# Rescheduling of the layer-0 mixer tail: convolution scratch, spatial-gate PSUM banks, and the order of the first output-projection granules across PE, ACT and DVE

A Trainium2 kernel in raw Bass, reviewed for correctness before it was run.

## The reference

~~~python
import jax, jax.numpy as jnp
from jax import lax
import numpy as np
D_MODEL = 1024
BATCH = 1
SEQ = 256
DEPTH = 2
CHUNK = 64
PLE_DIM = 256
EPS = 1e-6
N_EVEN = (DEPTH + 1) // 2
N_ODD = DEPTH // 2
MIX_WIDTH = D_MODEL
A_HEADS = 8
A_HEAD_DIM = MIX_WIDTH // 2 // A_HEADS
A_WIDTH = A_HEADS * A_HEAD_DIM
GMLP_BLOCK = 128
B_WIDTH = MIX_WIDTH - A_WIDTH
CONV_W = 3
AB_IN = 2 * A_WIDTH + 3 * B_WIDTH
C_HEAD_DIM = 128
C_HEADS = D_MODEL // C_HEAD_DIM
C_WIDTH = C_HEADS * C_HEAD_DIM
D_FF = ((8 * D_MODEL // 3 + 127) // 128) * 128
N_EXPERTS = 8
TOP_K = 2
E_FF = 7 * D_MODEL // 2
kernel_name = "hybrid_gmlp_shortconv_hgrn2_moe_trunk"
def rms_norm(x, g):
    xf = x.astype(jnp.float32)
    y = xf * lax.rsqrt(jnp.mean(xf * xf, axis=-1, keepdims=True) + EPS)
    return (y * g.astype(jnp.float32)).astype(x.dtype)
def layer_norm(x, g, b):
    xf = x.astype(jnp.float32)
    mu = jnp.mean(xf, axis=-1, keepdims=True)
    xc = xf - mu
    y = xc * lax.rsqrt(jnp.mean(xc * xc, axis=-1, keepdims=True) + EPS)
    return (y * g.astype(jnp.float32) + b.astype(jnp.float32)).astype(x.dtype)
def swiglu(h, w_gu, w_down):
    gate, up = jnp.split(h @ w_gu, 2, axis=-1)
    return (jax.nn.silu(gate) * up) @ w_down
def gmlp_spatial_gate(u, v, ln_g, ln_b, w_s, b_s):
    bsz, s, _ = u.shape
    nb = s // GMLP_BLOCK
    v = v.reshape(bsz, s, A_HEADS, A_HEAD_DIM)
    v = layer_norm(v, ln_g.reshape(A_HEADS, A_HEAD_DIM), ln_b.reshape(A_HEADS, A_HEAD_DIM))
    v = v.reshape(bsz, nb, GMLP_BLOCK, A_HEADS, A_HEAD_DIM)
    chunk_id = jnp.arange(GMLP_BLOCK) // CHUNK
    mask = chunk_id[None, :] <= chunk_id[:, None]
    w = jnp.where(mask[None], w_s, 0)
    f = jnp.einsum('hij,bnjhd->bnihd', w, v) + b_s.T[:, :, None]
    return u * f.reshape(bsz, s, A_WIDTH)
def causal_depthwise_conv(x, w):
    return lax.conv_general_dilated(
        x, w[:, None, :], window_strides=(1,), padding=[(CONV_W - 1, 0)],
        dimension_numbers=('NWC', 'WIO', 'NWC'), feature_group_count=x.shape[-1])
def mixer_ab(h, w_in, a_ln_g, a_ln_b, a_ws, a_bs, b_conv, w_out):
    z = h @ w_in
    u, v, xb, cg, bg = jnp.split(
        z, [A_WIDTH, 2 * A_WIDTH, 2 * A_WIDTH + B_WIDTH, 2 * A_WIDTH + 2 * B_WIDTH], axis=-1)
    ya = gmlp_spatial_gate(jax.nn.gelu(u), jax.nn.gelu(v), a_ln_g, a_ln_b, a_ws, a_bs)
    yb = bg * causal_depthwise_conv(cg * xb, b_conv)
    return jnp.concatenate([ya, yb], axis=-1) @ w_out
def hgrn2(h, w_in, lb, o_norm_g, w_out):
    bsz, s, _ = h.shape
    n = s // CHUNK
    q, f, i, g = jnp.split(h @ w_in, 4, axis=-1)
    forget = lb + (1.0 - lb) * jax.nn.sigmoid(f.astype(jnp.float32))
    log_f = jnp.log(forget)
    k = 1.0 - forget
    q = jax.nn.silu(q.astype(jnp.float32))
    i = i.astype(jnp.float32)
    def to_chunks(t):
        return t.reshape(bsz, n, CHUNK, C_HEADS, C_HEAD_DIM).transpose(1, 0, 3, 2, 4)
    causal = jnp.tril(jnp.ones((CHUNK, CHUNK), dtype=bool))
    def step(state, inp):
        qc, kc, ic, lfc = inp
        b = jnp.cumsum(lfc, axis=2)
        o_inter = jnp.einsum('bhtk,bhkv->bhtv', qc * jnp.exp(b), state)
        diff = b[:, :, :, None, :] - b[:, :, None, :, :]
        decay = jnp.exp(jnp.where(causal[:, :, None], diff, -jnp.inf))
        attn = jnp.einsum('bhtk,bhsk,bhtsk->bhts', qc, kc, decay)
        o = o_inter + jnp.einsum('bhts,bhsv->bhtv', attn, ic)
        b_last = b[:, :, -1:, :]
        k_dec = kc * jnp.exp(b_last - b)
        new_state = jnp.exp(b_last[:, :, 0, :])[..., None] * state + \
            jnp.einsum('bhsk,bhsv->bhkv', k_dec, ic)
        return new_state, o
    state0 = jnp.zeros((bsz, C_HEADS, C_HEAD_DIM, C_HEAD_DIM), jnp.float32)
    _, o = lax.scan(step, state0, (to_chunks(q), to_chunks(k), to_chunks(i), to_chunks(log_f)))
    o = o.transpose(1, 0, 3, 2, 4).reshape(bsz, s, C_HEADS, C_HEAD_DIM).astype(h.dtype)
    o = rms_norm(o, o_norm_g.reshape(C_HEADS, C_HEAD_DIM)).reshape(bsz, s, C_WIDTH)
    return (o * jax.nn.silu(g)) @ w_out
def moe_swiglu(h, w_router, b_router, w_gu, w_down):
    logits = (h @ w_router).astype(jnp.float32) + b_router.astype(jnp.float32)
    top_logit, top_idx = lax.top_k(logits, TOP_K)
    top_w = jax.nn.softmax(top_logit, axis=-1)
    gates = jnp.sum(jax.nn.one_hot(top_idx, N_EXPERTS, dtype=jnp.float32) * top_w[..., None], axis=-2)
    gates = gates.astype(h.dtype)
    out = jnp.zeros_like(h)
    for e in range(N_EXPERTS):
        out = out + gates[..., e:e + 1] * swiglu(h, w_gu[e], w_down[e])
    return out
def setup_inputs(seed: int = 0) -> dict:
    key = jax.random.key(seed)
    ks = iter(jax.random.split(key, 32))
    f32 = jnp.float32
    def nrm(shape, scale):
        return jax.random.normal(next(ks), shape, f32) * scale
    return {
        "x": nrm((BATCH, SEQ, D_MODEL), 1.0),
        "p": nrm((DEPTH, BATCH, SEQ, PLE_DIM), 1.0),
        "norm_g": 1.0 + nrm((DEPTH, 4, D_MODEL), 0.1),
        "w_in_ab": nrm((N_EVEN, D_MODEL, AB_IN), D_MODEL ** -0.5),
        "a_ln_g": 1.0 + nrm((N_EVEN, A_WIDTH), 0.1),
        "a_ln_b": nrm((N_EVEN, A_WIDTH), 0.1),
        "a_ws": nrm((N_EVEN, A_HEADS, GMLP_BLOCK, GMLP_BLOCK), GMLP_BLOCK ** -0.5),
        "a_bs": 1.0 + nrm((N_EVEN, A_HEADS, GMLP_BLOCK), 0.1),
        "b_conv": nrm((N_EVEN, CONV_W, B_WIDTH), CONV_W ** -0.5),
        "w_out_ab": nrm((N_EVEN, MIX_WIDTH, D_MODEL), MIX_WIDTH ** -0.5),
        "ffn_w_gu": nrm((N_EVEN, D_MODEL, 2 * D_FF), D_MODEL ** -0.5),
        "ffn_w_down": nrm((N_EVEN, D_FF, D_MODEL), D_FF ** -0.5),
        "w_in_c": nrm((N_ODD, D_MODEL, 4 * C_WIDTH), D_MODEL ** -0.5),
        "lb_param": nrm((DEPTH, C_WIDTH), 0.5),
        "c_onorm_g": 1.0 + nrm((N_ODD, C_WIDTH), 0.1),
        "w_out_c": nrm((N_ODD, C_WIDTH, D_MODEL), C_WIDTH ** -0.5),
        "w_router": nrm((N_ODD, D_MODEL, N_EXPERTS), D_MODEL ** -0.5),
        "b_router": nrm((N_ODD, N_EXPERTS), 0.01),
        "e_w_gu": nrm((N_ODD, N_EXPERTS, D_MODEL, 2 * E_FF), D_MODEL ** -0.5),
        "e_w_down": nrm((N_ODD, N_EXPERTS, E_FF, D_MODEL), E_FF ** -0.5),
        "ple_w_proj": nrm((DEPTH, PLE_DIM, D_MODEL), PLE_DIM ** -0.5),
        "ple_w_gate": nrm((DEPTH, D_MODEL, D_MODEL), D_MODEL ** -0.5),
    }
def reference(x, p, norm_g, w_in_ab, a_ln_g, a_ln_b, a_ws, a_bs, b_conv, w_out_ab,
              ffn_w_gu, ffn_w_down, w_in_c, lb_param, c_onorm_g, w_out_c,
              w_router, b_router, e_w_gu, e_w_down, ple_w_proj, ple_w_gate):
    sm = jax.nn.softmax(lb_param.astype(jnp.float32), axis=0)
    lower_bounds = jnp.cumsum(sm, axis=0) - sm[0:1]
    for layer in range(DEPTH):
        j = layer // 2
        hn = rms_norm(x, norm_g[layer, 0])
        if layer % 2 == 0:
            mix = mixer_ab(hn, w_in_ab[j], a_ln_g[j], a_ln_b[j], a_ws[j], a_bs[j],
                           b_conv[j], w_out_ab[j])
        else:
            mix = hgrn2(hn, w_in_c[j], lower_bounds[layer], c_onorm_g[j], w_out_c[j])
        x = x + rms_norm(mix, norm_g[layer, 1])
        hn = rms_norm(x, norm_g[layer, 2])
        if layer % 2 == 0:
            ffn = swiglu(hn, ffn_w_gu[j], ffn_w_down[j])
        else:
            ffn = moe_swiglu(hn, w_router[j], b_router[j], e_w_gu[j], e_w_down[j])
        x = x + rms_norm(ffn, norm_g[layer, 3])
        gate = jax.nn.sigmoid(x @ ple_w_gate[layer])
        x = x + gate * (p[layer] @ ple_w_proj[layer])
    return x
_drawn_inputs = setup_inputs
def setup_inputs(seed=0):
    import zlib
    import numpy as np
    out = dict(_drawn_inputs(seed))
    spreads = {}
    factors = {}
    for name, (base, spread) in spreads.items():
        noise = np.random.default_rng([zlib.crc32(name.encode()), seed]).standard_normal(out[name].shape)
        drawn = base * np.exp(spread * noise) if base else spread * noise
        out[name] = __import__('jax').numpy.asarray(drawn.astype(out[name].dtype))
    for name, factor in factors.items():
        out[name] = (out[name] * factor).astype(out[name].dtype)
    return out
~~~

## The kernel before

This version passed the check below.

Parts that the change does not touch are left out, as marked.

~~~python
from contextlib import ExitStack
import concourse.bass as bass
from concourse import mybir
ALU = mybir.AluOpType
ACT = mybir.ActivationFunctionType
AXX = mybir.AxisListType.X
F32 = mybir.dt.float32
F32R = mybir.dt.float32r
BF16 = mybir.dt.bfloat16
I32 = mybir.dt.int32
U8 = mybir.dt.uint8
P = 128
RING = 6
RAW = 3
GW = 2048
HW = GW // 2
N = 512
EPS = 1e-6
V_N00, V_N02, V_N10, V_N12, V_LB0, V_LB1, V_ABS, V_CONV, V_COLS = 0, 8, 16, 24, 32, 40, 48, 56, 68
def trunk(nc, x_d, pT_d, columns_d, norm_g, w_in_ab, a_ln_g, a_ln_b, wsT_d, w_out_ab, ffn_w_gu,
          ffn_w_down, w_in_c, c_onorm_g, w_out_c, w_router, b_router, e_w_gu, e_w_down,
          ple_w_proj, ple_w_gate, out_d):
    _, SEQ, D = x_d.shape
    T = SEQ // P
    KT = D // P
    HK = KT // 2
    FF = ffn_w_down.shape[1]
    FB = FF // 256
    E = e_w_down.shape[1]
    EF = e_w_down.shape[2]
    EU = EF // N
    ITEM = 6 * EU
    XTRA = T * P * 2 // (P + 1)
    ITEMS = E + XTRA
    HEADS, HD = 8, 128
    AH, AD = wsT_d.shape[1], a_ln_g.shape[1] // wsT_d.shape[1]
    AW = AH * AD
    G_AB = 0
    G_OUT = G_AB + 2 * 5
    G_FFN = G_OUT + 4
    G_PLE0 = G_FFN + 3 * FB
    G_INC = G_PLE0 + 5
    G_OUTC = G_INC + 16
    G_MOE = G_OUTC + 4
    assert G_MOE % RING == 0 and ITEM % RING == 0 and G_MOE % RAW == 0
    with ExitStack() as ctx:
        def sb(name, shape, dt=F32):
            return ctx.enter_context(nc.sbuf_tensor(name, shape, dt))
        def sem(name):
            return ctx.enter_context(nc.semaphore(name))
# ... lines 51 to 54 left out
        xn = sb("xn", [P, T, D])
        xT_hi = sb("xT_hi", [P, KT, SEQ], F32R)
        xT_lo = sb("xT_lo", [P, KT, SEQ], F32R)
        gain = sb("gain", [P, D])
        hT_hi = sb("hT_hi", [P, N], F32R)
        hT_lo = sb("hT_lo", [P, N], F32R)
        SC = sb("SC", [P, 9 * 1024 + 8])
        ident = sb("ident", [P, P])
        ones = sb("ones", [P, P])
        before = sb("before", [P, P])
        iota_c = sb("iota_c", [P, P])
        seg = sb("seg", [P, 7, P], U8)
        zeros = sb("zeros", [P, N], BF16)
        junk = sb("junk", [P, T * D], BF16)
        vcol = sb("vcol", [P, V_COLS])
        wr_hi = sb("wr_hi", [P, KT, E], F32R)
        wr_lo = sb("wr_lo", [P, KT, E], F32R)
        br = sb("br", [P, E])
        ss = sb("ss", [P, 8])
        nr = sb("nr", [P, 3, 16])
        lbc = sb("lbc", [P, 4, HEADS])
        rt = sb("rt", [P, 384])
        tab = sb("tab", [P, 2, T, ITEMS + 2])
        selT = sb("selT", [P, T, P], F32R)
        cur = sb("cur", [P, 2, T])
        itab = sb("itab", [1, 8], I32)
        PS = ctx.enter_context(nc.psum_tensor("PS", [P, 8, N], F32))
        def area(k, n=1):
            return SC[:, 1024 * k:1024 * (k + n)]
        wr = SC[:, 1024:1024 + KT * E].rearrange("p (k e) -> p k e", k=KT)
        av = area(0).rearrange("p (t n) -> p t n", t=T)
        xb = area(1).rearrange("p (t n) -> p t n", t=T)
        bg = area(2).rearrange("p (t n) -> p t n", t=T)
        wsT = area(4).rearrange("p (h i) -> p h i", h=AH)
        lng = SC[:, 5 * 1024:5 * 1024 + AW]
        lnb = SC[:, 5 * 1024 + AW:6 * 1024]
        vc = area(6).rearrange("p (t n) -> p t n", t=T)
        sq = area(7).rearrange("p (t n) -> p t n", t=T)
        cT = SC[:, 8 * 1024:8 * 1024 + HK * (SEQ + 2)].rearrange("p (k s) -> p k s", k=HK)
        conv = area(6).rearrange("p (k s) -> p k s", k=HK)
        ybT = area(7).rearrange("p (k s) -> p k s", k=HK)
        uu = xn[:, 0, :].rearrange("p (t n) -> p t n", t=T)
        ya = xn[:, 1, :].rearrange("p (t n) -> p t n", t=T)
        yg = (area(5).rearrange("p (c n) -> p c n", c=2), area(8).rearrange("p (c n) -> p c n", c=2))
        sg = junk[:, :].bitcast(F32)[:, 0:N]
        hh = junk[:, :].bitcast(F32)[:, N:2 * N]
        pT_in = SC[:, 4 * 1024 + 512:5 * 1024]
        pgate = area(6, 2).rearrange("p (t c n) -> p t c n", t=T, c=2)
        qT = area(0, 2).rearrange("p (h s) -> p h s", h=HEADS)
        kT = area(2, 2).rearrange("p (h s) -> p h s", h=HEADS)
        attn = area(4, 2).rearrange("p (h t n) -> p h t n", h=HEADS, t=T)
        attx = area(6).rearrange("p (h n) -> p h n", h=HEADS)
        iv = area(7, 2).rearrange("p (t n) -> p t n", t=T)
        f_nat = area(4, 2).rearrange("p (t n) -> p t n", t=T)
        q_nat = area(7, 2).rearrange("p (t n) -> p t n", t=T)
        fT = xn[:, :, :].rearrange("p t n -> p (t n)").rearrange("p (h s) -> p h s", h=HEADS)
        tot = area(6)
        oo = area(0, 2).rearrange("p (t n) -> p t n", t=T)
        osq = area(2, 2)
        gg = xn
        acc = area(0, 2).rearrange("p (t n) -> p t n", t=T)
        ye_hi, ye_lo = xT_hi[:, :, P:2 * P], xT_lo[:, :, P:2 * P]
        sel = SC[:, 4 * 1024:4 * 1024 + T * P].rearrange("p (t c) -> p t c", t=T)
        x_full = [sem(f"x_full{t}") for t in range(T)]
        raw_full = [(sem(f"raw_full{i}a"), sem(f"raw_full{i}b")) for i in range(RING)]
        hi_done, lo_done, used = sem("hi_done"), sem("lo_done"), sem("used")
        gain_full, gain_free = sem("gain_full"), sem("gain_free")
        columns_full, router_full, ws_full, ln_full, p_full = (
            sem("columns_full"), sem("router_full"), sem("ws_full"), sem("ln_full"), sem("p_full"))
        consts, seg_in = sem("consts"), sem("seg_in")
# ... lines 125 to 130 left out
        v_gelu, vn_ready, xb_ready, c_ready, bg_ready, u_ready = (
            sem("v_gelu"), sem("vn_ready"), sem("xb_ready"), sem("c_ready"), sem("bg_ready"), sem("u_ready"))
        cT_psum, cT_ready, bgT_psum, yb_ready, gm_done, ya_ready = (
            sem("cT_psum"), sem("cT_ready"), sem("bgT_psum"), sem("yb_ready"), sem("gm_done"), sem("ya_ready"))
        yT_psum, ybT_ready, yb_act, ya_act, yaT_ready = sem("yT_psum"), sem("ybT_ready"), sem("yb_act"), sem("ya_act"), sem("yaT_ready")
        y_tile0 = sem("y_tile0")
        silu_done, h_ready, cur_step = sem("silu_done"), sem("h_ready"), sem("cur_step")
# ... lines 138 to 153 left out
        stored = sem("stored")
        more_raw = [area(k, 2) for k in (2, 5, 7)]
        def raw_slot(g):
            return g % RAW if g < G_MOE else g % RING
# ... lines 158 to 166 left out
        def _(sp):
            def load(g, src, turns=0, first=False):
                back = RAW if g < G_MOE or first else RING
                for s in range(2):
                    part = slice(s * HW, (s + 1) * HW)
                    if g >= RAW:
                        sp.wait_ge(lo_done, turns * 2 * RING + (2 * (g - back) + s + 1))
                    sp.dma_start(raw_part(g, s), src[:, part]).then_inc(raw_full[raw_slot(g)][s], 16)
            for t in range(T):
                sp.dma_start(x[:, t, :], x_d[0, t * P:(t + 1) * P, :]).then_inc(x_full[t], 16)
# ... lines 177 to 211 left out
            dn = e_w_down[0].rearrange("e f n -> e (f n)")
            def unit_gu(g, e, u, turns, first=False):
                for q in range(4):
                    if first and q == RAW:
                        sp.wait_ge(o_ready, T)
                    src = e_w_gu[bass.ds(e, 1), bass.ds(u * 4 + q, 1), :, :]
                    load(g + q, src.rearrange("e g p n -> p (e g n)"), turns, first and q < RAW)
            def unit_down(g, e, u, turns):
# ... lines 220 to 250 left out
        def _(pool):
            count = [0]
            def step(ins):
                count[0] += 1
                ins.then_inc(pool_step, 1)
                pool.wait_ge(pool_step, count[0])
            step(pool.memset(ident[:, :], 0.0))
            step(pool.affine_select(out=ident[:, :], in_=ident[:, :], compare_op=ALU.not_equal, fill=1.0, base=0,
                                    pattern=[[-1, P]], channel_multiplier=1))
            step(pool.memset(ones[:, :], 1.0))
# ... lines 261 to 285 left out
        def _(pe):
            def split_matmul(out, a_hi, a_lo, b_hi, b_lo, start, stop):
                pe.matmul(out, a_hi, b_hi, start=start, stop=False, skip_group_check=True)
                pe.matmul(out, a_lo, b_hi, start=False, stop=False, skip_group_check=True)
                return pe.matmul(out, a_hi, b_lo, start=False, stop=stop, skip_group_check=True)
            banks_of = ((0, 1), (2, 3), (4, 5), (6, 7), (4, 6), (5, 7))
            OUT = 4
            def part(g, s, t, pair, h, first, last):
                for j in (2 * s, 2 * s + 1):
                    r = slice(j * N, (j + 1) * N)
                    tok = slice(t * P, (t + 1) * P)
                    m = split_matmul(PS[:, banks_of[pair][t], :], xT_hi[:, HK * h + j, tok], xT_lo[:, HK * h + j, tok],
                                     w_hi[:, g % RING, r], w_lo[:, g % RING, r],
                                     first and j == 0, last and j == HK - 1)
                return m
            def half_granule(g, pair, h, first, last, turns=0):
                for s in range(2):
                    pe.wait_ge(lo_done, turns * 2 * RING + (2 * g + s + 1))
                    for t in range(T):
                        m = part(g, s, t, pair, h, first, last)
                    m.then_inc(used, 1)
            def tile_by_tile(granules, ready, turn=(), closing=False, turns=0):
                for t in range(T):
                    if ready is not None:
# ... lines 310 to 319 left out
                    if t == 0 and closing:
                        m.then_inc(y_tile0, 1)
            def turn_x(src, t):
                for b in range(2):
                    for j in range(HK):
                        kt = HK * b + j
                        m = pe.transpose(PS[:, 4 + 2 * t + b, j * P:(j + 1) * P], src[:, t, kt * P:(kt + 1) * P],
                                         ident[:, :])
                    m.then_inc(xT_psum, 1)
            def turn_xn(n, t):
                pe.wait_ge(xn_ready, T * n + t + 1)
                turn_x(xn, t)
            pe.wait_ge(consts, 1)
            turn_xn(0, 0)
            tile_by_tile([(G_AB + k, k // 2, k % 2, k % 2 == 0, k % 2 == 1) for k in range(4)], 0,
                         [lambda: turn_xn(0, 1)])
            for n in range(2, 4):
                for h in range(2):
                    half_granule(G_AB + 2 * n + h, n, h, h == 0, h == 1)
            pe.wait_ge(c_ready, 1)
            for k in range(HK):
                for t in range(T):
                    c = (k % 2) * SEQ + t * P
                    m = pe.transpose(PS[:, 2 + k // 2, c:c + P], xb[:, t, k * P:(k + 1) * P], ident[:, :])
            m.then_inc(cT_psum, 1)
            pe.wait_ge(v_gelu, 1)
            for h in range(2):
                half_granule(G_AB + 8 + h, 0, h, h == 0, h == 1)
            pe.wait_ge(bg_ready, 1)
            for k in range(HK):
                for t in range(T):
                    c = (k % 2) * SEQ + t * P
                    m = pe.transpose(PS[:, 4 + k // 2, c:c + P], bg[:, t, k * P:(k + 1) * P], ident[:, :])
            m.then_inc(bgT_psum, 1)
            pe.wait_ge(s_wsE, 1)
            pe.wait_ge(vn_ready, 1)
            for h in range(AH):
                o = PS[:, 6 + h // 4, (h % 4) * P:(h % 4 + 1) * P].rearrange("p (t d) -> p t d", t=T)
                m = pe.matmul(o, wsT[:, h, :], vc[:, :, h * AD:(h + 1) * AD], start=True, stop=True,
                              skip_group_check=True)
            m.then_inc(gm_done, 1)
            pe.wait_ge(ya_ready, 1)
            pe.wait_ge(cT_ready, 1)
            for k in range(HK):
                for t in range(T):
                    c = (k % 2) * SEQ + t * P
                    m = pe.transpose(PS[:, 2 + k // 2, c:c + P], ya[:, t, k * P:(k + 1) * P], ident[:, :])
            m.then_inc(yT_psum, 1)
            pe.wait_ge(yb_ready, 1)
            for c in range(2):
                half_granule(G_OUT + c, OUT + c, 1, True, False)
            pe.wait_ge(yaT_ready, 1)
            tile_by_tile([(G_OUT + 2 + c, OUT + c, 0, False, True) for c in range(2)], None, closing=True)
            def clear(banks):
                for b in banks:
                    pe.matmul(PS[:, b, :], zeros[:, 0:P], zeros[:, :], start=True, stop=False, skip_group_check=True)
            def ffn_gu(g, turns=0):
                half_granule(g, 0, 0, True, False, turns)
                half_granule(g + 1, 0, 1, False, True, turns)
            def ffn_turn(n):
                pe.wait_ge(h_ready, n)
                hv = hh.rearrange("p (t q r) -> p t r q", t=T, r=2)
                for r in range(2):
                    for t in range(T):
                        c = (r * T + t) * P
                        m = pe.transpose(PS[:, 2, c:c + P], hv[:, t, r, :], ident[:, :])
                m.then_inc(hT_psum, 1)
            def ffn_down(g, n, turns=0):
                pe.wait_ge(hT_ready, n)
                for r in range(2):
                    pe.wait_ge(lo_done, turns * 2 * RING + (2 * g + r + 1))
                    for c in range(2):
                        for t in range(T):
                            a = slice((r * T + t) * P, (r * T + t + 1) * P)
                            w = slice(r * D + c * N, r * D + (c + 1) * N)
                            m = split_matmul(PS[:, 4 + 2 * t + c, :], hT_hi[:, a], hT_lo[:, a],
                                             w_hi[:, g % RING, w], w_lo[:, g % RING, w], False, False)
                    m.then_inc(used, 1)
            def ffn_last(g, n):
                pe.wait_ge(hT_ready, n)
                pe.wait_ge(lo_done, 2 * g + 2)
                for t in range(T):
                    for r in range(2):
                        for c in range(2):
                            a = slice((r * T + t) * P, (r * T + t + 1) * P)
                            w = slice(r * D + c * N, r * D + (c + 1) * N)
                            m = split_matmul(PS[:, 4 + 2 * t + c, :], hT_hi[:, a], hT_lo[:, a],
                                             w_hi[:, g % RING, w], w_lo[:, g % RING, w], False, r == 1)
                        if t == T - 1:
                            m.then_inc(used, 1)
                    if t == 0:
                        m.then_inc(y_tile0, 1)
            turn_xn(1, 0)
            tile_by_tile([(G_FFN, 0, 0, True, False), (G_FFN + 1, 0, 1, False, True)], T, [lambda: turn_xn(1, 1)])
            clear(range(4, 8))
            ffn_turn(1)
# ... lines 416 to 421 left out
            def ple(layer, g, turned, following, turns=0):
# ... lines 423 to 437 left out
                turn(0)
                tile_by_tile([(g + 1 + j, OUT + j // 2, j % 2, j % 2 == 0, j % 2 == 1) for j in range(4)],
                             (2 if layer == 0 else 6) * T, [lambda: turn(1)] + following, True, turns)
            ple(0, G_PLE0, T, [lambda: turn_xn(2, 0)])
            def proj(n, evac=None):
                c, h = n // 2, n % 2
                if evac:
                    pe.wait_ge(*evac)
                half_granule(G_INC + n, c % 2, h, h == 0, h == 1)
            def turn_heads(src, signal):
                for hd in range(HEADS):
                    for t in range(T):
                        c = (hd % 2) * SEQ + t * P
                        m = pe.transpose(PS[:, 4 + hd // 2, c:c + P], src[:, t, hd * P:(hd + 1) * P], ident[:, :])
                    if hd % 2:
                        m.then_inc(signal, 1)
# ... lines 454 to 578 left out
            def item(i, last):
# ... lines 580 to 592 left out
                with pe.Fori(0, EU - 1) as u:
                    unit_gu(G_MOE + 4, i * EU + u)
                    unit_down(G_MOE + 8, i * EU + u + (FB + 1), False, i * EU + u)
                    unit_turn(i * EU + u + (FB + 2))
                if last:
# ... lines 598 to 612 left out
            with pe.Fori(0, last_item) as i:
                item(i, False)
            item(last_item, True)
            pe.wait_ge(ye_ready, last_item + 2)
# ... lines 617 to 620 left out
        def _(act):
# ... lines 622 to 633 left out
            def xT(t, n, v):
                for b in range(2):
                    act.wait_ge(xT_psum, 2 * T * n + 2 * t + b + 1)
                    for j in range(HK):
                        kt, src = HK * b + j, PS[:, 4 + 2 * t + b, j * P:(j + 1) * P]
                        m = act.activation(xT_hi[:, kt, t * P:(t + 1) * P], src, ACT.Copy,
                                           scale=1.0 if v is None else vcol[:, v + kt:v + kt + 1])
                    m.then_inc(xT_act, 1)
            def square_y(k, t, src):
                for c in range(2):
                    if c == 1:
                        act.wait_ge(weighed, 2 * T * k + 2 * t + 1)
                    act.activation(junk[:, t * D + c * N:t * D + (c + 1) * N], src(t)[:, c, :], ACT.Square,
                                   accum_out=ss[:, 2 * c + t:2 * c + t + 1]).then_inc(y_squared, 1)
            def square_x(t):
# ... lines 649 to 669 left out
            for t in range(T):
                scale_x(t, 0)
            hi(0)
            act.wait_ge(columns_full, 16)
            xT(0, 0, V_N00)
            his(1, 3)
            hi(3)
            xT(1, 0, V_N00)
            act.wait_ge(router_full, 32)
            act.activation(wr_hi[:, :, :], wr[:, :, :], ACT.Copy).then_inc(s_wr, 1)
            act.wait_ge(exp_ask, 1)
            act.activation(lbc[:, 0:2, :], lbc[:, 2:4, :], ACT.Exp).then_inc(exp_done, 1)
            his(4, 7)
            product(G_AB + 2)
            act.activation(av, PS[:, 0:2, :], ACT.Gelu_apprx_tanh).then_inc(v_gelu, 1)
            his(7, 9)
            product(G_AB + 4)
            act.activation(xb, PS[:, 2:4, :], ACT.Copy).then_inc(xb_ready, 1)
            his(9, 12)
            product(G_AB + 8)
            act.activation(bg, PS[:, 6:8, :], ACT.Copy).then_inc(bg_ready, 1)
            act.wait_ge(cT_psum, 1)
            act.activation(cT[:, :, 2:SEQ + 2], PS[:, 2:4, :].rearrange("p b (k s) -> p (b k) s", k=2),
                           ACT.Copy).then_inc(cT_ready, 1)
            his(12, 14)
            product(G_AB + 10)
            act.activation(uu, PS[:, 0:2, :], ACT.Gelu_apprx_tanh).then_inc(u_ready, 1)
            act.wait_ge(ybT_ready, 1)
            act.activation(xT_hi[:, HK:KT, :], ybT, ACT.Copy).then_inc(yb_act, 1)
            act.wait_ge(yT_psum, 1)
            act.activation(xT_hi[:, 0:HK, :], PS[:, 2:4, :].rearrange("p b (k s) -> p (b k) s", k=2),
                           ACT.Copy).then_inc(ya_act, 1)
            his(14, 18)
            norms(0, 1, G_FFN, 0, 1, V_N02, 1)
            his(18, 20)
            def silu():
                act.activation(sg.rearrange("p (t n) -> p t n", t=T), PS[:, 0:2, 0:256], ACT.Silu).then_inc(silu_done, 1)
            def hT(n):
                act.wait_ge(hT_psum, n)
                act.activation(hT_hi[:, :], PS[:, 2, :], ACT.Copy).then_inc(hT_act, 1)
            hi(20)
            product(G_FFN + 2)
            silu()
            hT(1)
            with act.Fori(0, (FB - 1) // 2) as it:
                for j in range(2):
                    hi(21 + 3 * j, it)
                    hi(22 + 3 * j, it)
                    product(G_FFN + 4 + 3 * j, it)
                    silu()
                    hi(23 + 3 * j, it)
                    hT(2 * it + (j + 2))
            act.wait_ge(y_tile0, 2)
            square_y(1, 0, in_psum)
            product(G_PLE0)
            square_y(1, 1, in_psum)
            def pT(n):
                act.wait_ge(p_full, 16 * n)
                act.activation(hT_hi[:, :], pT_in, ACT.Copy).then_inc(pT_act, 1)
            def gate(t):
                for c in range(2):
# ... lines 731 to 789 left out
            def xg(n):
                act.wait_ge(gat_done, n * 2)
                for k in range(KT):
                    m = act.activation(xT_hi[:, k, 0:P], PS[:, 6 + k // 4, (k % 4) * P:(k % 4 + 1) * P], ACT.Copy,
                                       scale=vcol[:, V_N12 + k:V_N12 + k + 1])
                m.then_inc(xg_act, 1)
# ... lines 796 to 799 left out
            def output(g, turns):
                product(g, turns)
                act.activation(ye_hi, PS[:, 4:6, :].rearrange("p b (k c) -> p (b k) c", k=HK), ACT.Copy).then_inc(ye_act, 1)
            def item(i, last):
                product(G_MOE + 2, i * EU)
# ... lines 805 to 848 left out
        def _(dve):
            count = [0]
            def step(ins):
                count[0] += 1
                ins.then_inc(dve_step, 1)
                dve.wait_ge(dve_step, count[0])
            def lo(g, turns=0):
                for s in range(2):
                    part = slice(s * HW, (s + 1) * HW)
                    dve.wait_ge(hi_done, turns * 2 * RING + (2 * g + s + 1))
                    dve.tensor_tensor(w_lo[:, g % RING, part], raw_part(g, s), w_hi[:, g % RING, part].bitcast(F32),
                                      ALU.subtract).then_inc(lo_done, 1)
            def los(a, b):
                for g in range(a, b):
                    lo(g)
            def rsqrt(c0, c1):
                v, y, a = (nr[:, k, c0:c1] for k in range(3))
# ... lines 866 to 871 left out
            def norm_x(n, t):
# ... lines 873 to 875 left out
                dve.sem_inc(rstd_ready, 1)
            def weigh_y(k, t, gains, src):
                dve.wait_ge(gain_full, 16 * gains)
                for c in (1, 0):
                    if c == 0:
                        dve.wait_ge(y_squared, 2 * T * k + 2 * t + 1)
                    dve.tensor_tensor(yg[t][:, c, :], src(t)[:, c, :], gain[:, c * N:(c + 1) * N], ALU.mult).then_inc(weighed, 1)
                dve.wait_ge(weighed, 2 * T * k + 2 * t + 2)
                if t == T - 1 and gains < 5:
# ... lines 885 to 895 left out
            def xT(t, n, v):
                for b in range(2):
                    dve.wait_ge(xT_act, 2 * T * n + 2 * t + b + 1)
                    for j in range(HK):
                        kt, src = HK * b + j, PS[:, 4 + 2 * t + b, j * P:(j + 1) * P]
                        dst, up = xT_lo[:, kt, t * P:(t + 1) * P], xT_hi[:, kt, t * P:(t + 1) * P].bitcast(F32)
                        if v is None:
                            m = dve.tensor_tensor(dst, src, up, ALU.subtract)
                        else:
                            m = dve.scalar_tensor_tensor(out=dst, in0=src, scalar=vcol[:, v + kt:v + kt + 1],
                                                         in1=up, op0=ALU.mult, op1=ALU.subtract)
                m.then_inc(xT_ready, 1)
            in_psum = lambda t: PS[:, 4 + 2 * t:6 + 2 * t, :]
# ... lines 909 to 922 left out
            norm_x(0, 1)
            lo(0)
            dve.wait_ge(columns_full, 16)
            xT(0, 0, V_N00)
            los(1, 4)
            xT(1, 0, V_N00)
            l0, l1 = vcol[:, V_LB0:V_LB0 + 8], vcol[:, V_LB1:V_LB1 + 8]
            step(dve.tensor_tensor(lbc[:, 0, :], l0, l1, ALU.max))
            step(dve.tensor_tensor(lbc[:, 2, :], l0, lbc[:, 0, :], ALU.subtract))
            step(dve.tensor_tensor(lbc[:, 3, :], l1, lbc[:, 0, :], ALU.subtract))
            dve.sem_inc(exp_ask, 1)
            dve.wait_ge(s_wr, 1)
            dve.tensor_tensor(wr_lo[:, :, :], wr[:, :, :], wr_hi[:, :, :].bitcast(F32), ALU.subtract).then_inc(s_wr, 1)
            dve.wait_ge(ws_full, 16)
            dve.memset(wsT[64:P, :, 0:64], 0.0).then_inc(s_wsE, 1)
# ... lines 938 to 950 left out
            step(dve.reciprocal(lbc[:, 3, :], lbc[:, 2, :]))
            step(dve.tensor_tensor(lbc[:, 0, :], lbc[:, 0, :], lbc[:, 3, :], ALU.mult))
            step(dve.tensor_tensor(lbc[:, 1, :], lbc[:, 1, :], lbc[:, 3, :], ALU.mult))
            step(dve.tensor_tensor(lbc[:, 2, :], lbc[:, 0, :], lbc[:, 1, :], ALU.add))
            step(dve.tensor_tensor(lbc[:, 0, :], lbc[:, 2, :], lbc[:, 0, :], ALU.subtract))
            step(dve.tensor_scalar(lbc[:, 1, :], lbc[:, 0, :], -1.0, 1.0, ALU.mult, ALU.add))
            los(4, 8)
            heads = "p t (h d) -> p (t h) d"
            AG = T * AH
            m1, m2 = rt[:, 0:AG], rt[:, AG:2 * AG]
            dve.wait_ge(v_gelu, 1)
            vh, ch, qh = av.rearrange(heads, h=AH), vc.rearrange(heads, h=AH), sq.rearrange(heads, h=AH)
            step(dve.tensor_reduce(m1, vh, AXX, ALU.add))
            step(dve.tensor_scalar(m1, m1, 1.0 / AD, None, ALU.mult))
            step(dve.tensor_tensor(ch, vh, m1.unsqueeze(2).broadcast_to([P, AG, AD]), ALU.subtract))
            lo(8)
            dve.wait_ge(xb_ready, 1)
            dve.wait_ge(used, 2 * (G_AB + 6))
            dve.tensor_tensor(xb, PS[:, 4:6, :], xb, ALU.mult).then_inc(c_ready, 1)
            step(dve.tensor_tensor(qh, ch, ch, ALU.mult))
            step(dve.tensor_reduce(m2, qh, AXX, ALU.add))
            step(dve.tensor_scalar(nr[:, 0, 0:AG], m2, 1.0 / AD, EPS, ALU.mult, ALU.add))
            rsqrt(0, AG)
            lo(9)
            step(dve.tensor_tensor(ch, ch, nr[:, 1, 0:AG].unsqueeze(2).broadcast_to([P, AG, AD]), ALU.mult))
            dve.wait_ge(ln_full, 32)
            step(dve.tensor_tensor(vc, vc, lng.unsqueeze(1).broadcast_to([P, T, AW]), ALU.mult))
            dve.tensor_tensor(vc, vc, lnb.unsqueeze(1).broadcast_to([P, T, AW]), ALU.add).then_inc(vn_ready, 1)
            los(10, 12)
            dve.wait_ge(cT_ready, 1)
            dve.wait_ge(gm_done, 1)
            for tap in range(3):
                for k in range(HK):
                    w = vcol[:, V_CONV + tap * HK + k:V_CONV + tap * HK + k + 1]
                    src = cT[:, k, tap:tap + SEQ]
                    if tap == 0:
                        m = dve.tensor_scalar(conv[:, k, :], src, w, None, ALU.mult)
                    else:
                        m = dve.scalar_tensor_tensor(out=conv[:, k, :], in0=src, scalar=w, in1=conv[:, k, :],
                                                     op0=ALU.mult, op1=ALU.add)
                step(m)
            dve.wait_ge(bgT_psum, 1)
            step(dve.tensor_tensor(ybT, conv, PS[:, 4:6, :].rearrange("p b (k s) -> p (b k) s", k=2), ALU.mult))
            dve.sem_inc(ybT_ready, 1)
            dve.wait_ge(u_ready, 1)
            for h in range(AH):
                src = PS[:, 6 + h // 4, (h % 4) * P:(h % 4 + 1) * P].rearrange("p (t d) -> p t d", t=T)
                cols = slice(h * AD, (h + 1) * AD)
                m = dve.scalar_tensor_tensor(out=ya[:, :, cols], in0=src, scalar=vcol[:, V_ABS + h:V_ABS + h + 1],
                                             in1=uu[:, :, cols], op0=ALU.add, op1=ALU.mult)
            m.then_inc(ya_ready, 1)
            dve.wait_ge(yb_act, 1)
            dve.tensor_tensor(xT_lo[:, HK:KT, :], ybT, xT_hi[:, HK:KT, :].bitcast(F32), ALU.subtract).then_inc(yb_ready, 1)
            dve.wait_ge(ya_act, 1)
            dve.tensor_tensor(xT_lo[:, 0:HK, :], PS[:, 2:4, :].rearrange("p b (k s) -> p (b k) s", k=2),
                              xT_hi[:, 0:HK, :].bitcast(F32), ALU.subtract).then_inc(yaT_ready, 1)
            los(12, 18)
            norms(0, 1, G_FFN, 1, 1, 0, V_N02, 1)
            los(18, 21)
            def hidden(n):
                dve.wait_ge(silu_done, n)
                dve.tensor_tensor(hh.rearrange("p (t n) -> p t n", t=T), sg.rearrange("p (t n) -> p t n", t=T),
                                  PS[:, 0:2, 256:512], ALU.mult).then_inc(h_ready, 1)
            def hT(n):
                dve.wait_ge(hT_act, n)
                dve.tensor_tensor(hT_lo[:, :], PS[:, 2, :], hT_hi[:, :].bitcast(F32), ALU.subtract).then_inc(hT_ready, 1)
            hidden(1)
            hT(1)
            with dve.Fori(0, (FB - 1) // 2) as it:
                for j in range(2):
                    lo(21 + 3 * j, it)
                    lo(22 + 3 * j, it)
                    hidden(2 * it + (j + 2))
                    lo(23 + 3 * j, it)
                    hT(2 * it + (j + 2))
            def pT(n):
                dve.wait_ge(pT_act, n)
                dve.tensor_tensor(hT_lo[:, :], pT_in, hT_hi[:, :].bitcast(F32), ALU.subtract).then_inc(pT_ready, 1)
            def embed(n, t, xr):
                for c in range(2):
                    g = pgate[:, t, c, :]
                    dve.wait_ge(gate_act, 2 * T * n + 2 * t + c + 1)
                    step(dve.tensor_tensor(g, g, PS[:, 2 * c + t, :], ALU.mult))
                dve.tensor_tensor(x[:, t, :].rearrange("p (c n) -> p c n", c=2), x[:, t, :].rearrange("p (c n) -> p c n", c=2),
                                  pgate[:, t, :, :], ALU.add).then_inc(x_ready, 1)
                dve.wait_ge(x_ready, xr + t + 1)
            dve.wait_ge(y_tile0, 2)
# ... lines 1038 to 1045 left out
            xT(0, 2, None)
            los(51, 52)
            xT(1, 2, None)
            los(52, 54)
            for t in range(T):
                if t:
                    los(54, 56)
                embed(0, t, 2 * T)
                norm_x(2, t)
                xT(t, 3, V_N10)
            los(56, 62)
            for hd in range(HEADS):
                dve.wait_ge(fT_act, hd // 2 + 1)
# ... lines 1059 to 1061 left out
            step(dve.tensor_scalar(kT, fT, -1.0, 1.0, ALU.mult, ALU.add))
            los(62, 64)
            dve.wait_ge(qT_act, 4)
            dve.sem_inc(qk_ready, 1)
            def meet(lv):
                at = attn.rearrange("p h t n -> p (h t) n")
                src = PS[:, 4:8, :].rearrange("p b (g n) -> p (b g) n", g=4)
                dve.wait_ge(at_done, lv + 1)
                if lv == 0:
                    step(dve.tensor_tensor(at, src, ident[:, :].unsqueeze(1).broadcast_to([P, 2 * HEADS, P]), ALU.mult))
                else:
                    step(dve.copy_predicated(at, seg[:, lv - 1, :].unsqueeze(1).broadcast_to([P, 2 * HEADS, P]), src))
            flat = "p h s -> p (h s)"
            qf, kf, ff = qT.rearrange(flat), kT.rearrange(flat), fT.rearrange(flat)
# ... lines 1076 to 1079 left out
            dve.sem_inc(qk_ready, 1)
            lo(64)
            for lv in range(1, 8):
                width, blocks = 2 ** (lv - 1), HEADS * SEQ // 2 ** (lv - 1)
# ... lines 1084 to 1091 left out
                dve.sem_inc(qk_ready, 1)
                lo(64 + lv)
                if lv < 7:
                    prev = totals[lv % 2][:, 0:blocks // 2]
# ... lines 1096 to 1102 left out
            dve.sem_inc(gain_free, 1)
            los(72, 74)
            for t in range(T):
                dve.wait_ge(o_sq, t + 1)
# ... lines 1107 to 1116 left out
                xT(t, 4, None)
            norms(2, 4, G_MOE, 4, 3, 3 * T, V_N12, 5, lambda: los(74, 76))
            chosen, ex, lm, lg = (rt[:, k * T * E:(k + 1) * T * E] for k in range(4))
            mx, rank = rt[:, 64:64 + T], rt[:, 80:80 + T * E]
# ... lines 1121 to 1203 left out
            def output(n):
                dve.wait_ge(ye_act, n)
                dve.tensor_tensor(ye_lo, PS[:, 4:6, :].rearrange("p b (k c) -> p (b k) c", k=HK), ye_hi.bitcast(F32),
                                  ALU.subtract).then_inc(ye_ready, 1)
            def add_output(i, steps):
                dve.tensor_copy(cur[:, 1, :].unsqueeze(2), tab[:, 1, :, bass.ds(i, 1)]).then_inc(cur_step, 1)
# ... lines 1210 to 1261 left out
_INS = ["x", "p", "norm_g", "w_in_ab", "a_ln_g", "a_ln_b", "a_ws", "a_bs", "b_conv", "w_out_ab", "ffn_w_gu",
        "ffn_w_down", "w_in_c", "lb_param", "c_onorm_g", "w_out_c", "w_router", "b_router", "e_w_gu", "e_w_down",
        "ple_w_proj", "ple_w_gate"]
_LAID_OUT = ["x", "pT", "columns", "norm_g", "w_in_ab", "a_ln_g", "a_ln_b", "a_wsT", "w_out_ab", "ffn_w_gu",
# ... lines 1266 to 1277 left out
def kernel(**inputs):
# ... lines 1279 to 1294 left out
    for name in _LAID_OUT:
        a = _np.ascontiguousarray(data[name])
        arrays[f"in_{name}"] = a
        args.append(nc.dram_tensor(f"in_{name}", a.shape, _mybir.dt.from_np(a.dtype), kind="ExternalInput").ap())
    out = nc.dram_tensor("out_0", inputs["x"].shape, _mybir.dt.float32, kind="ExternalOutput").ap()
# ... lines 1300 to 1303 left out
~~~

## The change

The change lets the short-convolution branch of the layer-0 mixer run without waiting for the spatial-gate matmuls. The convolution gets the area that held the layer-norm gain and bias, the gate product moves to PSUM banks 2 and 3, and the transposes of `ya` move to banks 0 and 1. Banks 4 to 7 are then free earlier, so PE starts the first output-projection granule as soon as `yb` is ready. DVE takes `lo(12)` and `lo(13)` in places where it would otherwise wait.

~~~diff
--- before.py
+++ after.py
@@ -90,9 +90,9 @@
         lnb = SC[:, 5 * 1024 + AW:6 * 1024]
         vc = area(6).rearrange("p (t n) -> p t n", t=T)
         sq = area(7).rearrange("p (t n) -> p t n", t=T)
         cT = SC[:, 8 * 1024:8 * 1024 + HK * (SEQ + 2)].rearrange("p (k s) -> p k s", k=HK)
-        conv = area(6).rearrange("p (k s) -> p k s", k=HK)
+        conv = area(5).rearrange("p (k s) -> p k s", k=HK)
         ybT = area(7).rearrange("p (k s) -> p k s", k=HK)
         uu = xn[:, 0, :].rearrange("p (t n) -> p t n", t=T)
         ya = xn[:, 1, :].rearrange("p (t n) -> p t n", t=T)
         yg = (area(5).rearrange("p (c n) -> p c n", c=2), area(8).rearrange("p (c n) -> p c n", c=2))
@@ -352,23 +352,23 @@
                     m = pe.transpose(PS[:, 4 + k // 2, c:c + P], bg[:, t, k * P:(k + 1) * P], ident[:, :])
             m.then_inc(bgT_psum, 1)
             pe.wait_ge(s_wsE, 1)
             pe.wait_ge(vn_ready, 1)
+            pe.wait_ge(cT_ready, 1)
             for h in range(AH):
-                o = PS[:, 6 + h // 4, (h % 4) * P:(h % 4 + 1) * P].rearrange("p (t d) -> p t d", t=T)
+                o = PS[:, 2 + h // 4, (h % 4) * P:(h % 4 + 1) * P].rearrange("p (t d) -> p t d", t=T)
                 m = pe.matmul(o, wsT[:, h, :], vc[:, :, h * AD:(h + 1) * AD], start=True, stop=True,
                               skip_group_check=True)
             m.then_inc(gm_done, 1)
+            pe.wait_ge(yb_ready, 1)
+            half_granule(G_OUT, OUT, 1, True, False)
             pe.wait_ge(ya_ready, 1)
-            pe.wait_ge(cT_ready, 1)
             for k in range(HK):
                 for t in range(T):
                     c = (k % 2) * SEQ + t * P
-                    m = pe.transpose(PS[:, 2 + k // 2, c:c + P], ya[:, t, k * P:(k + 1) * P], ident[:, :])
+                    m = pe.transpose(PS[:, k // 2, c:c + P], ya[:, t, k * P:(k + 1) * P], ident[:, :])
             m.then_inc(yT_psum, 1)
-            pe.wait_ge(yb_ready, 1)
-            for c in range(2):
-                half_granule(G_OUT + c, OUT + c, 1, True, False)
+            half_granule(G_OUT + 1, OUT + 1, 1, True, False)
             pe.wait_ge(yaT_ready, 1)
             tile_by_tile([(G_OUT + 2 + c, OUT + c, 0, False, True) for c in range(2)], None, closing=True)
             def clear(banks):
                 for b in banks:
@@ -696,9 +696,9 @@
             act.activation(uu, PS[:, 0:2, :], ACT.Gelu_apprx_tanh).then_inc(u_ready, 1)
             act.wait_ge(ybT_ready, 1)
             act.activation(xT_hi[:, HK:KT, :], ybT, ACT.Copy).then_inc(yb_act, 1)
             act.wait_ge(yT_psum, 1)
-            act.activation(xT_hi[:, 0:HK, :], PS[:, 2:4, :].rearrange("p b (k s) -> p (b k) s", k=2),
+            act.activation(xT_hi[:, 0:HK, :], PS[:, 0:2, :].rearrange("p b (k s) -> p (b k) s", k=2),
                            ACT.Copy).then_inc(ya_act, 1)
             his(14, 18)
             norms(0, 1, G_FFN, 0, 1, V_N02, 1)
             his(18, 20)
@@ -977,9 +977,8 @@
             step(dve.tensor_tensor(vc, vc, lng.unsqueeze(1).broadcast_to([P, T, AW]), ALU.mult))
             dve.tensor_tensor(vc, vc, lnb.unsqueeze(1).broadcast_to([P, T, AW]), ALU.add).then_inc(vn_ready, 1)
             los(10, 12)
             dve.wait_ge(cT_ready, 1)
-            dve.wait_ge(gm_done, 1)
             for tap in range(3):
                 for k in range(HK):
                     w = vcol[:, V_CONV + tap * HK + k:V_CONV + tap * HK + k + 1]
                     src = cT[:, k, tap:tap + SEQ]
@@ -991,21 +990,24 @@
                 step(m)
             dve.wait_ge(bgT_psum, 1)
             step(dve.tensor_tensor(ybT, conv, PS[:, 4:6, :].rearrange("p b (k s) -> p (b k) s", k=2), ALU.mult))
             dve.sem_inc(ybT_ready, 1)
+            lo(12)
+            dve.wait_ge(yb_act, 1)
+            dve.tensor_tensor(xT_lo[:, HK:KT, :], ybT, xT_hi[:, HK:KT, :].bitcast(F32), ALU.subtract).then_inc(yb_ready, 1)
             dve.wait_ge(u_ready, 1)
+            dve.wait_ge(gm_done, 1)
             for h in range(AH):
-                src = PS[:, 6 + h // 4, (h % 4) * P:(h % 4 + 1) * P].rearrange("p (t d) -> p t d", t=T)
+                src = PS[:, 2 + h // 4, (h % 4) * P:(h % 4 + 1) * P].rearrange("p (t d) -> p t d", t=T)
                 cols = slice(h * AD, (h + 1) * AD)
                 m = dve.scalar_tensor_tensor(out=ya[:, :, cols], in0=src, scalar=vcol[:, V_ABS + h:V_ABS + h + 1],
                                              in1=uu[:, :, cols], op0=ALU.add, op1=ALU.mult)
             m.then_inc(ya_ready, 1)
-            dve.wait_ge(yb_act, 1)
-            dve.tensor_tensor(xT_lo[:, HK:KT, :], ybT, xT_hi[:, HK:KT, :].bitcast(F32), ALU.subtract).then_inc(yb_ready, 1)
+            lo(13)
             dve.wait_ge(ya_act, 1)
-            dve.tensor_tensor(xT_lo[:, 0:HK, :], PS[:, 2:4, :].rearrange("p b (k s) -> p (b k) s", k=2),
+            dve.tensor_tensor(xT_lo[:, 0:HK, :], PS[:, 0:2, :].rearrange("p b (k s) -> p (b k) s", k=2),
                               xT_hi[:, 0:HK, :].bitcast(F32), ALU.subtract).then_inc(yaT_ready, 1)
-            los(12, 18)
+            los(14, 18)
             norms(0, 1, G_FFN, 1, 1, 0, V_N02, 1)
             los(18, 21)
             def hidden(n):
                 dve.wait_ge(silu_done, n)
~~~

## The check

The check is the build for the chip, then a run in the instruction-level simulator with its race detector on. The run must end, and the outputs must be finite and agree with the reference within bounds. The ways it can end:

A. it passes
B. a data race: two accesses to the same memory (SBUF, PSUM or DRAM) that nothing orders, a PSUM bank conflict among them
C. a semaphore race: a wait that different increments can meet, or an increment or clear that is not ordered with a wait and can change what the wait sees
D. deadlock or hang: instructions wait on each other for ever, whether the build finds the cycle, the simulator stops, or the run times out
E. NaN or inf turns up in an output or on the way
F. wrong values: finite, but they differ from the reference by more than the check allows
G. a read of memory that was never written or still holds another tile's data, or an access out of bounds
H. the build refuses the kernel: no space, an operand or instruction that the hardware rules do not allow, or a check of the builder such as low-precision accumulation
I. the chip stops the program with an error

## The review, before the run

The risk lies in reused banks, reused SBUF areas, and the cross-engine waits that moved.

**Banks 2 and 3 (`cT`, then the gate product).** PE writes the `cT` transposes and ACT copies them out with `.then_inc(cT_ready, 1)`. PE now runs `pe.wait_ge(cT_ready, 1)` before the gate matmuls, so the new writer follows the last reader. DVE reads the product after `dve.wait_ge(gm_done, 1)`. PE next writes bank 2 in `ffn_turn`, long after it has waited for `ya_ready`. Safe.

**Banks 0 and 1 (`u`, then `ya` transposed).** ACT reads `u` and raises `u_ready`. DVE waits for that before computing `ya`, and PE waits for `ya_ready` before the transposes. ACT reads after `yT_psum` and DVE after `ya_act`. PE passes `yaT_ready` before the FFN granules write these banks. ACT and DVE slices both changed to `PS[:, 0:2, :]`. Safe.

**Banks 4 to 7 (output).** `banks_of[4]` is (4, 6) and `banks_of[5]` is (5, 7). DVE has read banks 4 and 5 for `ybT` in a `step` before `yb_ready`. ACT has read banks 6 and 7 before `bg_ready`, for which PE has waited. The gate product no longer occupies 6 and 7, so granule 10 may precede `ya_ready`. The intervening transposes go to banks 0 and 1, so no start flag touches the open groups in 4 and 6.

**`xT_hi` and `xT_lo`.** Granules 10 and 11 use h=1, blocks 4 to 7. ACT overwrites those after `product(G_AB + 10)`, when all earlier readers are done. While PE reads them, ACT and DVE write only blocks 0 to 3. The closing granules wait for `yaT_ready`.

**Counts and deadlock.**
- Granules still run 10, 11, 12, 13, so `used` and `lo_done` keep their order.
- `lo(12)` needs `hi_done` 25 and 26. `hi(12)` runs before ACT waits for `ybT_ready`. Its load needs `lo(9)`, and its ring slot needs granule 6.
- `hi(13)` needs `lo(10)`. Granules 10 and 11 need `lo(10)` and `lo(11)`, which DVE issues before the convolution.
- DVE waits for `yb_act`, which needs only `ybT_ready` and earlier work. It then waits for `gm_done`, which PE raises before waiting for `yb_ready`.
- `ya_act` needs `yT_psum`, which needs granule 10 and `ya_ready`; both are available.
- `hi(16)` and `hi(17)` need granules 10 and 11, and neither granule waits for later DVE work. No cycle exists.

**Area 5 (`lng`, `lnb`, now `conv`).** This place deserves the least trust. `conv` is 4 × 256 = 1024 columns, exactly the area. The DMA fill is covered by `ln_full`. The `lng` read is a `step`. The `lnb` read is the add that raises `vn_ready`, for which DVE never waits.

Removing `gm_done` also removes the transitive wait on that add. The blocks k=2 and k=3 of tap 0 overwrite `lnb` with only DVE program order behind the read. This is a write after a read on one strict FIFO engine. Four full `lo` operations stand between the two, so the earlier read cannot see the later write. The add's destination, `vc` in area 6, is no longer touched by `conv`, so no unwaited write followed by a read or write appears. Only a detector that demands a semaphore for a same-engine write after read would object.

`conv` is next overwritten by `yg[0]`, after the stepped `ybT` read. `vc` stays intact while PE reads it.

**Left-out code.** A load that relied on `lo(12)` or `yb_ready` to imply `gm_done` would now be loose. The one candidate visible is `pT_in` over `wsT`. It is needed only after the FFN, so its load is probably much later.

**Numerics and layout.** Arithmetic, shapes and dtypes are unchanged. Both gate loops use `2 + h // 4`, and both transpose ends use k // 2.

Chances: A 0.82, B 0.11, C 0.01, D 0.02, E 0.01, F 0.02, G 0.005, H 0.005, I 0.00.

Forecast: A.

## The result

The version failed with a data race.

~~~text
RaceCondition: Single-core race (core 0)
WRITE(SC) without proper synchronization with prior op READ(SC) which is DVE instruction #107, but this WRITE is only synchronized with DVE instructions through #106.
Prior Instruction I-5119 : DVE TensorTensor wait:S[dve_step]>=59 out=[dt.float32@SC_set+6144:[[9224, 128], [1, 1024]]] in=[dt.float32@SC_set+6144:[[9224, 128], [1, 1024]], dt.float32@SC_set+5632:[[9224, 128], [0, 2], [1, 512]]] op=AluOpType.add  update:S[vn_ready]++1
Current Instruction I-5131 : DVE TensorScalarPtr out=[dt.float32@SC_set+5632:[[9224, 128], [1, 256]]] in=[dt.float32@SC_set+8708:[[9224, 128], [1, 256]], dt.float32@vcol_set+58:[[68, 128], [1, 1]]] op0=AluOpType.mult reverse0=False op1=AluOpType.bypass reverse1=False apply_transpose=False is_tensor_scalar_addr=False is_scalar_tensor_tensor=False is_tensor_tensor_scan=False negate_second_output=False 
~~~

## The repair

A later version passed the same check. Against the failing version:

~~~diff
--- before.py
+++ after.py
@@ -972,18 +972,19 @@
             step(dve.tensor_scalar(nr[:, 0, 0:AG], m2, 1.0 / AD, EPS, ALU.mult, ALU.add))
             rsqrt(0, AG)
             lo(9)
             step(dve.tensor_tensor(ch, ch, nr[:, 1, 0:AG].unsqueeze(2).broadcast_to([P, AG, AD]), ALU.mult))
             dve.wait_ge(ln_full, 32)
             step(dve.tensor_tensor(vc, vc, lng.unsqueeze(1).broadcast_to([P, T, AW]), ALU.mult))
             dve.tensor_tensor(vc, vc, lnb.unsqueeze(1).broadcast_to([P, T, AW]), ALU.add).then_inc(vn_ready, 1)
             los(10, 12)
             dve.wait_ge(cT_ready, 1)
+            dve.wait_ge(vn_ready, 1)
             for tap in range(3):
                 for k in range(HK):
                     w = vcol[:, V_CONV + tap * HK + k:V_CONV + tap * HK + k + 1]
                     src = cT[:, k, tap:tap + SEQ]
                     if tap == 0:
                         m = dve.tensor_scalar(conv[:, k, :], src, w, None, ALU.mult)
                     else:
                         m = dve.scalar_tensor_tensor(out=conv[:, k, :], in0=src, scalar=w, in1=conv[:, k, :],
                                                      op0=ALU.mult, op1=ALU.add)
~~~

## Why

**The fault.** The change moves `conv` from `area(6)` to `area(5)` and deletes `dve.wait_ge(gm_done, 1)` in front of the tap loop. Area 5 is not empty: `lng` covers columns 5120 to 5631 and `lnb` covers 5632 to 6143. The last DVE reader of `lnb` is this add:

`dve.tensor_tensor(vc, vc, lnb.unsqueeze(1).broadcast_to([P, T, AW]), ALU.add).then_inc(vn_ready, 1)`

It is not wrapped in `step`, and no DVE line shown waits for `vn_ready`. The only wait shown is on PE.

**The arithmetic of the message.**
- The prior instruction, I-5119, reads `SC` at +5632 with 512 columns and updates `vn_ready`. It is the `lnb` add.
- The current instruction, I-5131, writes `SC` at +5632, which is 5120 + 2·256. It reads +8708, which is 8192 + 2·258, and `vcol` column 58, which is `V_CONV` + 2. It is therefore tap 0, k = 2.
- Blocks k = 0 and 1 write 5120 to 5631, the old `lng`. The multiply that reads `lng` is a `step`, so they are ordered. Block k = 2 is the first to touch `lnb`.
- The detector says the write is synchronized with DVE only through #106, while the add is #107. The add's own `S[dve_step]>=59` orders what precedes it, not the add.

No other wait closes the gap. The four subtractions of `los(10, 12)` wait for `hi_done`, and the loop then waits for `cT_ready`. That signal descends from `c_ready`, which DVE raises earlier than the add.

**Why the version before passed.** Besides ordering the later read of the gate product, which the moved wait still does, its `dve.wait_ge(gm_done, 1)` did two jobs for `conv`. PE waits for `vn_ready` before the gate matmuls and raises `gm_done` after them. The wait therefore protected `vc` in area 6 while PE read it, and also proved through PE that the add had finished. Moving `conv` out of area 6 removed the need for the first job. The second became necessary for the `lnb` read, and nothing replaced it.

**The repair.** It is one line, `dve.wait_ge(vn_ready, 1)`, before the tap loop. The only visible increment of `vn_ready` is the one on the add, so the wait holds `conv` until the add has completed its read of `lnb`. It orders exactly the pair in the message, so it supplies the missing order and does not merely hide the report.

It cannot deadlock, because the add precedes it in the same DVE stream. It does not bring back the wait on the gate matmuls, so the convolution still need not wait for them. Wrapping the add in `step` would give the same order by another wait, but cannot be swapped in as it stands, since the add must still raise `vn_ready` for PE (not run).

**What has nothing to do with it.** The repaired version keeps the gate product in banks 2 and 3, the `ya` transposes in banks 0 and 1, the early `half_granule(G_OUT, OUT, 1, True, False)`, the earlier `yb_ready`, and the split `lo(12)` and `lo(13)`. It passed, so none of these fails the check.

**Not settled.** No run shows wrong numbers from this race. The failing run reported the race, not a comparison of values.

## On a chip

Harm on a chip looks unlikely but is not shown either way. The Trainium skill's "VectorE: DVE Perf Modes" page measures stale data only for a read after a write on one engine, and nothing shown measures a write after a read between two instructions. Here four `lo` subtractions and two `conv` blocks on the same in-order queue stand between the `lnb` read and the overwrite, so the missing order is mainly what the checker objects to.

## The review in hindsight

The review named the cause and chose another letter. It found the exact pair: "The blocks k=2 and k=3 of tap 0 overwrite `lnb` with only DVE program order behind the read", and it saw that deleting `gm_done` removed the transitive wait.

The step that went wrong came next: "This is a write after a read on one strict FIFO engine. … Only a detector that demands a semaphore for a same-engine write after read would object." That is an argument about the machine, while the question was about a run with a race detector. It was assumed, without checking, that the detector accepts program order for this kind of pair.

The code gave a hint the other way, though most of its same-engine waits serve a read after a write. DVE's `step` raises `dve_step` and immediately waits for it, and the layer-norm chain wraps each DVE operation that a later DVE operation depends on. The `lng` multiply, whose columns `conv` also overwrites, is a `step`; the `lnb` add is the exception. In the version before, the add was covered by `gm_done` ahead of the tap loop.

With the place found and no wait to close it, B deserved far more than 0.11. Nothing contradicts the remaining findings on banks, counts and deadlock: the repaired version passed with those parts unchanged.

## What to carry to other kernels

When a scratch buffer moves to a new area, list the last reader and the last writer on each engine of everything that lived there, and find for each a wait or an explicit drain that proves its completion, even when reader and new writer are on the same engine. This race detector did not accept program order on DVE for a write after a read, even with six other DVE operations in between (four `lo` subtractions and two `conv` blocks). When a wait is removed, ask what it proved through other engines as well as what it names: `gm_done` also proved `vn_ready`.
